# A change to a kernel

A Trainium2 kernel in raw Bass. Each change is traced through the code before it is run; then its result is given, and at the end why.

## The inputs

From the reference program:

~~~python
D_MODEL = 1024
BATCH = 1
SEQ = 256
DEPTH = 2
MEM_LEN = 256
N_BRANCHES = 4
MIX_WIDTH = D_MODEL // N_BRANCHES
HEAD_DIM = 64
MIX_HEADS = MIX_WIDTH // HEAD_DIM
NSA_CMP_LEN = 32
NSA_CMP_STRIDE = 16
NSA_SLC_LEN = 64
NSA_TOP_N = 8
NSA_WINDOW = 512
Q_BLOCK = 128
FORCE_BONUS = 1e4
N_BUCKETS = 32
MAX_DISTANCE = 128
RET_CHUNK = 128
ROPE_BASE = 10000.0
RET_NORM_EPS = 1e-5
RWKV_DECAY_LORA = 32
RWKV_AAA_LORA = 32
RWKV_GATE_LORA = 64
RWKV_GN_EPS = 64e-5
RWKV_SIZES = (MIX_WIDTH, MIX_WIDTH, MIX_WIDTH, RWKV_DECAY_LORA, RWKV_AAA_LORA, RWKV_GATE_LORA)
RWKV_COLS = sum(RWKV_SIZES)
CONV_WIDTH = 3
XA_HEADS = 4
XA_HEAD_DIM = D_MODEL // XA_HEADS
D_FF = 4 * D_MODEL
IN_SIZES = (MIX_WIDTH, 6 * HEAD_DIM, 3 * MIX_HEADS, 4 * MIX_WIDTH, RWKV_COLS, 3 * MIX_WIDTH, N_BRANCHES * D_MODEL)
IN_COLS = sum(IN_SIZES)
RMS_EPS = 1e-6
NEG_INF = -1e30
DEPTH_2 = 1
D_MIX = D_MODEL
SB_HEAD_DIM = 64
D_SB = D_MIX // 2
SB_HEADS = D_SB // SB_HEAD_DIM
BLOCK_Q = 128
LRU_BLOCKS = 4
def setup_inputs(seed=0):
    out = dict(first_inputs(seed))
    for name, value in second_inputs(seed + 1).items():
        if name != "x":
            out[name + "_2"] = value
    return out
def setup_inputs(seed=0):
    import zlib
    import numpy as np
    out = dict(_drawn_inputs(seed))
    spreads = {}
    factors = {'nsa_cmp_pe': 4.692,
     'ret_norm_g': 5.121,
     'rwkv_w2': 3.081,
     'rwkv_a0': 2.768,
     'rwkv_k_k': 5.525,
     'rwkv_k_a': 4.495,
     'rwkv_ln_g': 5.468,
     'rwkv_ln_b': 5.367,
     'ln_xa_pre': 2.763,
     'ln_xa_post': 2.814,
     'ln_mlp_pre': 2.766,
     'ln_mlp_post': 2.922,
     'q_norm_g_2': 8.0,
     'k_norm_g_2': 6.375,
     'lru_conv_b_2': 6.573,
     'lru_wa_2': 2.692,
     'lru_ba_2': 22.869,
     'lru_bx_2': 8.0,
     'conf_dw_b_2': 5.305,
     'conf_ln_g_2': 4.628,
     'conf_ln_b_2': 64.0,
     'conf_pw_b_2': 6.47,
     'norm2_g_2': 4.125}
    for name, (base, spread) in spreads.items():
        noise = np.random.default_rng([zlib.crc32(name.encode()), seed]).standard_normal(out[name].shape)
        drawn = base * np.exp(spread * noise) if base else spread * noise
        out[name] = jnp.asarray(drawn.astype(out[name].dtype))
    for name, factor in factors.items():
        out[name] = (out[name] * factor).astype(out[name].dtype)
    return out
~~~

## The kernel

This version passes the check below. Parts that the changes do not touch are left out, as marked.

~~~python
import math
from contextlib import ExitStack
import numpy as np
import concourse.bass as bass
from concourse import mybir
F32 = mybir.dt.float32
FR = mybir.dt.float32r
ALU = mybir.AluOpType
ACT = mybir.ActivationFunctionType
AX = mybir.AxisListType
MUL, ADD, SUB, MAX = ALU.mult, ALU.add, ALU.subtract, ALU.max
RING = 5
UNIT = 2048
ARENA = 17600
# ... lines 15 to 36 left out
def shape_constants():
    c = np.zeros((128, SHAPE_COLS.n), np.float32)
    once = np.zeros((128, ONCE_COLS.n), np.float32)
    def put(name, a):
        arr, cols = (c, SHAPE_COLS) if name in SHAPE_COLS.at else (once, ONCE_COLS)
        o, n = cols.at[name]
        arr[:a.shape[0], o:o + n] = a
# ... lines 44 to 47 left out
    rot = np.zeros((128, 128), np.float32)
# ... lines 49 to 63 left out
    half = 32
# ... lines 65 to 70 left out
    lev = np.zeros((128, 7, 128), np.float32)
# ... lines 72 to 82 left out
    dec = np.zeros((128, 4, 384), np.float64)
# ... lines 84 to 89 left out
    for nm, v in (("eps6", 1e-6), ("eps5", 1e-5), ("eps64", 64e-5)):
        put(nm, np.full((128, 1), v, np.float32))
    return c, once
def in_columns():
    q = list(range(0, 256))
    kc, vc, ks, vs, kw, vw = [list(range(256 + 64 * i, 320 + 64 * i)) for i in range(6)]
# ... lines 96 to 108 left out
    big, wide, half = [(8, 256)] * 2, [(4, 512)] * 2, [(2, 1024)] * 2
    out = []
    for _ in range(2):
# ... lines 112 to 116 left out
class Stream:
    def __init__(self, key):
        self.key, self.n, self.ops = key, 0, []
    def put(self, fn, deps, inc=True):
        self.ops.append((tuple(d for d in deps if d is not None), fn, inc))
        if inc:
            self.n += 1
        return (self.key, self.n)
# ... lines 125 to 135 left out
    def run(self, eng, sems, ops, seen):
        for deps, fn, inc in ops:
            need = {}
            for k, v in deps:
                need[k] = max(need.get(k, 0), v)
            for k, v in need.items():
                if seen.get(k, 0) < v:
                    eng.wait_ge(sems[k], v)
                    seen[k] = v
            if fn is None:
                continue
# ... lines 147 to 153 stand in the diff
            return ctx.enter_context(nc.sbuf_tensor(name, [128, n], F32))
        ring = sb("ring", RING * UNIT)
        cst = sb("cst", SHAPE_COLS.n)
        par = sb("par", PAR_COLS.n)
        X = sb("resid", 2048)
        hl = ctx.enter_context(nc.sbuf_tensor("hl", [128, 3 * 4096], FR))
        ht = ctx.enter_context(nc.sbuf_tensor("ht", [128, 4096], FR))
        ax = ctx.enter_context(nc.sbuf_tensor("ax", [128, 4096], FR))
        arena = sb("arena", ARENA)
        psum = ctx.enter_context(nc.psum_tensor("psum", [128, 8, 512], F32))
        P, A, V, G, S, D = (Stream(k) for k in "PAVGSD")
        sems = {k: ctx.enter_context(nc.semaphore(f"s_{k}")) for k in "PAVGSD"}
        dma_n = {}
        def dma(stream, key, dst, src, deps=()):
            if key not in sems:
                sems[key] = ctx.enter_context(nc.semaphore(f"s_{key}"))
                dma_n[key] = 0
            dma_n[key] = dma_n.get(key, 0) + 16
            sem = sems[key]
            stream.put(lambda e: e.dma_start(dst, src).then_inc(sem, 16), deps, inc=False)
            return (key, dma_n[key])
        def C(name):
            o, n = SHAPE_COLS.at[name]
            return cst[:, o:o + n]
# ... lines 178 to 184 left out
        def vt(o, a, b, op, *deps):
            return V.put(lambda e: e.tensor_tensor(o, a, b, op), (V.now(), *deps))
        def vs(o, a, s1, s2, op0, op1, *deps):
            if s2 is None:
                return V.put(lambda e: e.tensor_scalar(o, a, s1, None, op0), (V.now(), *deps))
            return V.put(lambda e: e.tensor_scalar(o, a, s1, s2, op0, op1), (V.now(), *deps))
        def vst(o, a, s, b, op0, op1, *deps):
            return V.put(lambda e: e.scalar_tensor_tensor(out=o, in0=a, scalar=s, in1=b, op0=op0, op1=op1),
                         (V.now(), *deps))
        def vc(o, a, *deps):
            return V.put(lambda e: e.tensor_copy(o, a), (V.now(), *deps))
        def vr(o, a, op, *deps):
            return V.put(lambda e: e.tensor_reduce(o, a, AX.X, op), (V.now(), *deps))
        def vrec(o, a, *deps):
            return V.put(lambda e: e.reciprocal(o, a), (V.now(), *deps))
        def vset(o, v, *deps):
            return V.put(lambda e: e.memset(o, v), (V.now(), *deps))
        def act(o, a, f, *deps, bias=0.0, scale=1.0, acc=None):
            if acc is None:
                return A.put(lambda e: e.activation(o, a, f, bias=bias, scale=scale), (A.now(), *deps))
            return A.put(lambda e: e.activation(o, a, f, bias=bias, scale=scale, accum_out=acc), (A.now(), *deps))
        def ac(o, a, *deps):
            return A.put(lambda e: e.activation(o, a, ACT.Copy), (A.now(), *deps))
        def mm(o, pairs, *deps, start=True, stop=True, skip=False):
            n = len(pairs)
            for i, (a, b) in enumerate(pairs):
                tok = P.put(lambda e, a=a, b=b, i=i: e.matmul(o, a, b, start=start and i == 0,
                                                              stop=stop and i == n - 1, skip_group_check=skip),
                            deps if i == 0 else (), inc=i == n - 1)
            return tok
        def tr(o, a, *deps):
            return P.put(lambda e: e.transpose(o, a, C("ident")), deps)
        free = [(i, None) for i in range(8)]
        def bank():
            return free.pop(0)
        def give(b, tok):
            free.append((b, tok))
# ... lines 222 to 224 left out
        def fetch(n, slot, *deps):
# ... lines 226 to 229 left out
            dst = slot[:, 0:k * w]
# ... lines 231 to 233 left out
        def split():
# ... lines 235 to 239 left out
            raw = slot[:, 0:n]
            hi, lo = hl[:, 4096 * s:4096 * s + n], hl[:, 4096 * s + 2048:4096 * s + 2048 + n]
# ... lines 242 to 253 left out
        def mm3(o, ops, *deps, start=True, stop=True):
            pairs = []
            for (ah, al_), (bh, bl) in ops:
                pairs += [(ah, bh), (ah, bl), (al_, bh)]
            return mm(o, pairs, *deps, start=start, stop=stop)
        def cut(dst, src, *deps):
            a = ac(dst[0], src, *deps)
            return vt(dst[1], src, dst[0].bitcast(F32), SUB, a)
        ar = {"n": 0}
        def al(*dims):
            n = int(np.prod(dims))
            o = ar["n"]
            ar["n"] += n
            ar["m"] = max(ar.get("m", 0), ar["n"])
            v = arena[:, o:o + n]
            if len(dims) == 2:
                v = v.rearrange("p (a b) -> p a b", a=dims[0])
            if len(dims) == 3:
                v = v.rearrange("p (a b c) -> p a b c", a=dims[0], b=dims[1])
            return v
        def again(ap, c):
            dims = "p a b -> p (a b)"
# ... lines 276 to 282 stand in the diff
            if name in dbg:
                t = dma(D, "dbg", dbg[name], ap, [q.now() for q in (P, A, V, G)])
                for q in (P, A, V, G):
                    q.put(None, (t,), inc=False)
        t_cst = dma(A, "c0", cst[:, :], CS)
        t_par = dma(A, "c1", par[:, :], PR)
        Xv = X[:, :].rearrange("p (t d) -> p t d", t=2)
        t_x = dma(A, "c2", Xv, x_in.rearrange("b (t p) d -> p (b t) d", t=2))
        def pair8(t):
            return tuple(t[:, 2048 * i:2048 * i + 2048].rearrange("p (k t) -> p k t", k=8) for i in range(2))
        hTv, axv = pair8(ht), pair8(ax)
        causal, onehot = al(384), al(512)
        t_once = dma(A, "c4", arena[:, 0:896], CO[:, 0:896])
        for q in (P, A, V, G):
            q.put(None, (t_cst, t_par, t_x, t_once), inc=False)
        def rsq(o, a, scale, eps, *deps):
            t = act(o, a, ACT.Sqrt, *deps, bias=C(eps), scale=scale)
            return vrec(o, o, t)
        def norm_T(src, dst, gname, junk, rs, xn, full=None):
            for t in range(2):
                a = act(junk, src[:, t, :], ACT.Square, V.now(), acc=rs[:, t:t + 1])
# ... lines 304 to 319 left out
        def post_add(banks, gb, tgb, toks, rs, tmp):
            for t in range(2):
                for j in range(2):
                    a = act(tmp[:, 0:512], psum[:, banks[t][j], :], ACT.Square, toks[t][j], V.now(),
                            acc=rs[:, 2 * t + j:2 * t + j + 1])
# ... lines 325 to 345 left out
        def proj(rhs, *deps):
            wh, wl, tw = unit()
            b, r = bank()
            for q in range(wh.shape[2] // 128):
                cs = slice(128 * q, 128 * q + 128)
                tok = mm3(psum[:, b, 256 * q:256 * q + 256],
                          [((wh[:, k, cs], wl[:, k, cs]), (rhs[0][:, k, :], rhs[1][:, k, :])) for k in range(8)],
                          r, tw, *deps)
            done(tok)
            return b, tok
        def proj_rows(rhs, *deps):
            wh, wl, tw = unit()
            b, r = bank()
            w = wh.shape[2]
            for t in range(2):
                ts = slice(128 * t, 128 * t + 128)
                tok = mm3(psum[:, b, 256 * t:256 * t + w],
                          [((rhs[0][:, k, ts], rhs[1][:, k, ts]), (wh[:, k, :], wl[:, k, :])) for k in range(8)],
                          r, tw, *deps)
            done(tok)
            return b, tok
        def kview(w, k=8):
            return w.rearrange("p (k n) -> p k n", k=k)
        def half(b, q=None):
            v = psum[:, b, :].rearrange("p (q n) -> p q n", q=2)
            return v if q is None else v[:, q, :]
# ... lines 372 to 378 left out
        def head_norm(o, eps, cen, sqb, rb, *deps):
            b, r = bank()
            p = mm(psum[:, b, :], [(C("bones"), o.rearrange("p a b -> p (a b)"))], r, *deps)
            v = vst(cen, half(b), -1.0 / 64, o, MUL, ADD, p)
            give(b, v)
            head_stats(cen, eps, 1.0 / 64, sqb, rb)
            return vt(cen, cen, rb, MUL)
        def gpost(l, i):
            gbt = al(1024)
            return gbt, dma(D, "gb", gbt, GB[l * 3 + i:l * 3 + i + 1, :].broadcast_to([128, 1024]))
# ... lines 389 to 393 left out
        a = ac(rowb[0:4, :], psum[0:4, b, :], p)
        give(b, a)
        t1 = dma(D, "hk", scratch, rowb[0:4, :], (a,))
        hank = al(4, 384)
        t2 = dma(D, "hk", hank, bass.AP(tensor=scratch.tensor, offset=0, ap=[[1, 128], [512, 4], [1, 384]]), (t1,))
        bm = al(4, 384)
        for h in range(4):
            b, r = bank()
            p = mm(psum[:, b, 0:384], [(C("rev"), hank[:, h, :])], r, t2)
# ... lines 403 to 417 stand in the diff
            t_bm = dma(D, "bm", bm, bias_d, (t_bias,))
            cw = al(32, 128)
            t_cw = dma(D, "cw", cw.rearrange("p a b -> p (a b)"), CW[l])
            kcT, ksT, kwT = al(256), al(256), al(256)
            b, tok = proj(hTv, th)
            for h in range(4):
                e = 64 * (h % 2)
                a = ac(qz[e:e + 64, h, :], half(b, h // 2)[e:e + 64, :], tok, z0)
            tq = a
            give(b, a)
            b, tok = proj(hTv)
            tkc = ac(kcT, half(b, 0), tok)
            tks = ac(ksT, half(b, 1))
            give(b, tks)
            b, tok = proj(hTv)
            tkw = ac(kwT, half(b, 0), tok)
            give(b, tkw)
            vg = al(2, 140)
            b, tok = proj_rows(hTv)
            tvg = ac(vg, half(b)[:, :, 0:140], tok)
            give(b, tvg)
            gt = al(2, 12)
            a = act(gt, vg[:, :, 128:140], ACT.Tanh, scale=0.5)
            tg = vs(gt, gt, 0.5, 0.5, MUL, ADD, a)
            gtv = gt.rearrange("p t (h b) -> p t h b", b=3)
            Xc = al(32, 15)
            pe = R(f"pe{l}")
            for q in range(2):
                tx = vt(Xc[:, 16 * q:16 * q + 16, :], kcT[:, 16 * q:16 * q + 240].rearrange("p (n l) -> p l n", l=16),
                        pe[:, 16 * q:16 * q + 16].unsqueeze(2).broadcast_to([128, 16, 15]), ADD, tkc)
            kcmp = al(16)
            b, r = bank()
            tok = mm(psum[:, b, 0:15], [(cw[0:64, i, :], Xc[0:64, i, :]) for i in range(32)], r, t_cw, tx)
            tkcmp = ac(kcmp[:, 0:15], psum[:, b, 0:15], tok)
            give(b, tkcmp)
            VB = al(4, 64)
            z1 = vset(VB.rearrange("p a b -> p (a b)"), 0.0)
            b, r = bank()
            tok = mm(psum[0:15, b, 0:64], [(Xc[64:128, i, :], cw[64:128, i, 0:64]) for i in range(32)], r)
# ... lines 457 to 462 stand in the diff
                o = 31 + 128 * (1 - t)
                vc(BC[:, 4 * t:4 * t + 4, :], bm[:, :, o:o + 16 * 14 + 1:16], t_bm)
            zc = vset(Sc.rearrange("p a b -> p (a b)"), 0.0)
            b, r = bank()
            for t in range(2):
                for h in range(4):
                    tok = mm(psum[:, b, 32 * (4 * t + h):32 * (4 * t + h) + 15],
                             [(qz[:, h, 128 * t:128 * t + 128], kcmp[:, 0:15])], r, tkcmp, tq)
            pc = psum[:, b, 0:256].rearrange("p (a n) -> p a n", n=32)[:, :, 0:15]
            Sv = Sc[:, :, 0:15]
            v = vst(Sv, pc, 0.125, BC, MUL, ADD, tok)
            give(b, v)
            vr(st[:, :, 0:1], Sv, MAX)
            v = vt(Sv, Sv, st[:, :, 0:1].broadcast_to([128, 8, 15]), SUB)
            a = act(Sv, Sv, ACT.Exp, v)
            vr(st[:, :, 1:2], Sv, ADD, a)
            vrec(st[:, :, 1:2], st[:, :, 1:2])
            for t in range(2):
                vst(st[:, 4 * t:4 * t + 4, 1:2], gtv[:, t, :, 0:1], C("rowf")[:, t:t + 1], st[:, 4 * t:4 * t + 4, 1:2],
                    MUL, MUL)
            v = vt(Sv, Sv, st[:, :, 1:2].broadcast_to([128, 8, 15]), MUL)
            pcT = al(2, 128)
            b, r = bank()
            for t in range(2):
                tok = tr(psum[:, b, 128 * t:128 * t + 128], Sc[:, 4 * t:4 * t + 4, :].rearrange("p a b -> p (a b)"), r, v)
# ... lines 488 to 526 stand in the diff
                    for e in range(2):
                        h = 2 * j + e
# ... lines 529 to 553 stand in the diff
                if i == 0:
                    for h in range(4):
                        e = 64 * (h % 2)
# ... lines 557 to 571 stand in the diff
                j = h // 2
                mm(psum[:, b, 0:256], [(rk[:, j, 0:128], rq[:, h, :])], r, tk, tq)
# ... lines 574 to 579 stand in the diff
                for e in range(2):
                    h = 2 * j + e
                    o = psum[64 * e:64 * e + 64, b, :]
                    mm(o[:, 0:128], [(rv[:, 0, 64 * h:64 * h + 64], att[:, h, 0:128])], r, v, trv)
                    tok = mm(o[:, 128:256], [(rv[:, 0, 64 * h:64 * h + 64], att[:, h, 128:256]),
# ... lines 585 to 590 stand in the diff
                v = vs(cen[:, j, :], cen[:, j, :], R(f"ret_g{l}")[:, j:j + 1], 0.5, MUL, MUL)
# ... lines 592 to 604 stand in the diff
                v = vst(zf[:, i, :], zf[:, i, :], R(f"mu{l}")[:, i:i + 1], zr[:, i, 1:257], MUL, ADD)
            r_, k_, v_, lo = zf[:, 0:2, :], zf[:, 2:4, :], zf[:, 4:6, :], zf[:, 6, :]
            ar["n"] = base
            lor = al(256)
            a = act(lor[0:32, :], lo[0:32, :], ACT.Tanh, v)
            a = ac(lor[32:64, :], lo[32:64, :])
            a = act(lor[64:128, :], lo[64:128, :], ACT.Tanh, scale=0.5)
            v = vs(lor[64:128, :], lor[64:128, :], 0.5, 0.5, MUL, ADD, a)
            lw, aa, gg = al(2, 256), al(2, 256), al(2, 256)
            hb = al(4)
            ar["n"] = base + 7 * 257 + 7 * 256
            vs(hb[:, 0:2], R(f"w0{l}"), 0.5, None, MUL, None)
            vh = vs(hb[:, 2:4], R(f"a0{l}"), 0.5, None, MUL, None)
            for nm, dst, rws in (("w2", lw, slice(0, 32)), ("a2", aa, slice(32, 64)), ("g2", gg, slice(64, 128))):
                b, r = bank()
                for j in range(2):
                    tok = mm(psum[:, b, 256 * j:256 * j + 256], [(R(f"lora{l}")[rws, 128 * j:128 * j + 128], lor[rws, :])], r, v)
                if nm == "g2":
                    a = ac(dst, half(b), tok)
                else:
                    o = 0 if nm == "w2" else 2
# ... lines 626 to 631 stand in the diff
            kk, t1_, t2_ = al(2, 256), al(2, 256), al(2, 256)
            for j in range(2):
                vs(kk[:, j, :], k_[:, j, :], R(f"k_k{l}")[:, j:j + 1], None, MUL, None)
            v = vt(t1_, kk, kk, MUL)
            b, r = bank()
            p = mm(psum[:, b, :], [(C("bones"), t1_.rearrange("p a b -> p (a b)"))], v, r)
            a = act(t2_, half(b), ACT.Sqrt, p)
            give(b, a)
# ... lines 640 to 645 stand in the diff
                vs(t1_[:, j, :], t1_[:, j, :], R(f"k_a{l}")[:, j:j + 1], None, MUL, None)
            vst(k2, t1_, 1.0, k_, ADD, MUL)
            vt(t1_, r_, k2, MUL)
            for j in range(2):
                v = vs(t1_[:, j, :], t1_[:, j, :], R(f"r_k{l}")[:, j:j + 1], None, MUL, None)
            b, r = bank()
            p = mm(psum[:, b, :], [(C("bones"), t1_.rearrange("p a b -> p (a b)"))], v, r)
# ... lines 653 to 658 stand in the diff
                V.put(lambda e, i=i: e.tensor_tensor_scan(cl[:, i, :], one, lwc[:, i, :], 0.0, MUL, ADD), (V.now(),))
            mid = al(4, 8)
            vs(mid[:, :, 0:1], cl[:, :, 63:64], 1.0, None, MUL, None)
            vt(mid[:, :, 1:2], cl[:, :, 127:128], mid[:, :, 0:1], SUB)
            vc(mid[:, :, 2:3], cl[:, :, 127:128])
            v = vt(cl, cl, mid[:, :, 0:1].broadcast_to([128, 4, 128]), SUB)
            Ep, Em, Eq = al(4, 128), al(4, 128), al(4, 128)
            act(Ep, cl, ACT.Exp, v)
            a = act(Em, cl, ACT.Exp, scale=-1.0)
            v = vt(cl, cl, lwc, SUB, a)
            act(Eq, cl, ACT.Exp, v)
            a = act(mid[:, :, 3:6], mid[:, :, 0:3], ACT.Exp)
            f4 = "p j (c n) -> p (j c) n"
            aPz, rPz = al(4, 256), al(4, 256)
            vset(aPz.rearrange("p a b -> p (a b)"), 0.0)
            vset(rPz.rearrange("p a b -> p (a b)"), 0.0)
            aP, rP, bP, kP = al(2, 256), al(2, 256), al(2, 256), al(2, 256)
            vst(aP.rearrange(f4, c=2), kk.rearrange(f4, c=2), -1.0, Eq, MUL, MUL, a)
            vt(rP.rearrange(f4, c=2), r_.rearrange(f4, c=2), Ep, MUL)
            vt(t1_, kk, aa, MUL)
            vt(bP.rearrange(f4, c=2), t1_.rearrange(f4, c=2), Em, MUL)
            vt(kP.rearrange(f4, c=2), k2.rearrange(f4, c=2), Em, MUL)
            for h in range(4):
# ... lines 682 to 687 stand in the diff
                for c in range(2):
                    for j in range(2):
                        tok = tr(psum[:, b, 256 * c + 128 * j:256 * c + 128 * j + 128],
                                 src[:, j, 128 * c:128 * c + 128], r, v)
                tm[nm] = al(2, 256)
                a = ac(tm[nm], half(b), tok)
                give(b, a)
            t_tm = a
            M = {}
            for c in range(2):
                for nm, lt, rt_, mk in (("ab", bP, aPz, "s_lt_t"), ("ak", kP, aPz, "s_lt_t"),
                                        ("rb", bP, rPz, "s_le_t"), ("rk", kP, rPz, "s_le_t")):
                    b, r = bank()
# ... lines 701 to 708 stand in the diff
            T, TT, U, Am = {}, {}, {}, {}
            for c in range(2):
                T[c], TT[c] = again(aPz, c), again(rPz, c)
                U[c], Am[c] = again((bP, kP)[c], 0), again((kk, k2)[c], 0)
                for h in range(4):
# ... lines 714 to 741 stand in the diff
                b, r = bank()
                if c:
                    for j in range(2):
                        v = vs(Mm[:, j, :], Ms[:, j, :], midv[:, j, c, 3:4], None, MUL, None)
                for j in range(2):
                    o = psum[:, b, 128 * j:128 * j + 128]
                    if c:
                        mm(o, [(aP[:, j, cs], Mm[:, j, :])], r, v, stop=False, skip=True)
                    for e in range(2):
                        h = 2 * j + e
                        tok = mm(o[:, 64 * e:64 * e + 64], [(M["ak", c][:, h, :], tm["v"][:, c, 64 * h:64 * h + 64])],
                                 r, t_tm, v, start=not c, skip=True)
                a = ac(Rb, psum[:, b, 0:256], tok)
                give(b, a)
                b, r = bank()
                for h in range(4):
                    tok = mm(psum[:, b, 64 * h:64 * h + 64], [(TT[c][:, h, :], Rb[:, 64 * h:64 * h + 64])], r, a, tT_[c])
                a = ac(Ub, psum[:, b, 0:256], tok)
                give(b, a)
                b, r = bank()
                for j in range(2):
                    o = psum[:, b, 128 * j:128 * j + 128]
                    if c:
                        mm(o, [(Mm[:, j, :], rP[:, j, cs])], r, v, stop=False, skip=True)
                    for e in range(2):
                        h = 2 * j + e
                        tok = mm(o[64 * e:64 * e + 64, :], [(Ub[:, 64 * h:64 * h + 64], M["rb", c][:, h, :]),
                                                            (tm["v"][:, c, 64 * h:64 * h + 64], M["rk", c][:, h, :])],
                                 r, a, start=not c, skip=True)
                a2 = ac(yT[:, :, cs], psum[:, b, 0:256].rearrange("p (a n) -> p a n", a=2), tok)
                give(b, a2)
                if c == 0:
                    b, r = bank()
                    for j in range(2):
                        js = slice(128 * j, 128 * j + 128)
                        tok = mm(psum[:, b, js], [(tm["b"][:, c, js], Ub[:, js]), (tm["k"][:, c, js], tm["v"][:, c, js])],
                                 r, a)
                    for j in range(2):
                        v = vst(Ms[:, j, :], psum[:, b, 128 * j:128 * j + 128], midv[:, j, c, 4:5], C("bdiag"),
                                MUL, MUL, tok)
                    give(b, v)
            head_norm(yT, "eps64", t1_, t2_, Ep.rearrange("p (a c) b -> p a (c b)", a=2), a2)
            for j in range(2):
                vs(t1_[:, j, :], t1_[:, j, :], R(f"ln_g{l}")[:, j:j + 1], R(f"ln_b{l}")[:, j:j + 1], MUL, ADD)
# ... lines 786 to 802 stand in the diff
                for k in (1, 2):
                    vst(xt[:, j, :], u[:, j, k:k + 256], cv[:, 2 * k + j:2 * k + j + 1], xt[:, j, :], MUL, ADD)
# ... lines 805 to 814 stand in the diff
                wh, wl, tw = unit()
                for jj in range(4):
                    b, r = bank()
                    for q in range(2):
                        cs = slice(256 * jj + 128 * q, 256 * jj + 128 * q + 128)
                        tok = mm3(half(b, q), [((wh[:, k, cs], wl[:, k, cs]), (oT[m][0][:, k, :], oT[m][1][:, k, :]))
# ... lines 821 to 827 stand in the diff
                    if m == 3:
                        v = vs(dst, dst, 0.5, None, MUL, None)
                        v = cut(tuple(x[:, 2 * jj:2 * jj + 2, :] for x in hTv), dst, v)
                done(tok)
            banks, toks = tok_out(hTv, v)
            gb, tgb = gpost(l, 0)
            rs, tmp = al(8), al(1024)
            post_add(banks, gb, tgb, toks, rs, tmp)
# ... lines 836 to 839 left out
            th = norm_T(Xv, hTv, f"g_xa{l}", junk, rs, xn)
            ar["n"] = 0
            mem_s, junk2, rs2 = al(2, 1024), al(1024), al(8)
            tm_ = dma(D, "mem", mem_s, mem_in.rearrange("b (t p) d -> p (b t) d", t=2), (th, P.now(), A.now()))
            V.put(None, (tm_,), inc=False)
            A.put(None, (tm_,), inc=False)
            vmn = norm_T(mem_s, axv, f"g_mem{l}", junk2, rs2, mem_s)
            qx, kx, vx = al(8, 256), al(8, 256), al(2, 1024)
            for dst, rhs, dep in ((qx, hTv, th), (kx, axv, vmn)):
                for g in range(4):
                    b, tok = proj(rhs, dep)
                    a = ac(dst[:, 2 * g:2 * g + 2, :], half(b), tok, V.now())
# ... lines 852 to 857 left out
            for t in range(2):
                for hp in range(2):
# ... lines 860 to 867 left out
                    for e in range(2):
                        aa_ = act(pr[:, i + e, :], half(b, e), ACT.Exp, v, bias=f[:, i + e, 1:2], scale=1.0 / 16,
                                  acc=f[:, i + e, 2:3])
# ... lines 871 to 889 left out
            gb, tgb = gpost(l, 1)
# ... lines 891 to 900 left out
            acc = [[bank() for _ in range(2)] for _ in range(2)]
# ... lines 902 to 928 left out
            gb, tgb = gpost(l, 2)
# ... lines 930 to 943 left out
        base = ar["n"]
# ... lines 945 to 949 left out
        sqb, rb = al(2, 256), al(2, 256)
# ... lines 951 to 972 left out
        for dst, f_ in ((zx[:, :, 3:259], None), (xg, None), (cvl, None), (cgt, ACT.Tanh)):
# ... lines 974 to 980 left out
        for hg in range(4):
# ... lines 982 to 984 left out
            ab = al(2, 384)
# ... lines 986 to 1044 left out
        for nm, dst, o in (("wa", t1, 0), ("wx", t2, 2)):
# ... lines 1046 to 1169 left out
        tok = mm(psum[:, b, 64:96], [(C("ones"), mk_[:, 0, :]), (C("ones"), mk_[:, 1, :])])
# ... lines 1171 to 1177 left out
        keep = ({q: q.n for q in (P, A, V, G, S, D)}, list(free), dict(wr), dict(landed), dict(ready),
                dict(dma_n), ar["n"], list(hl_free))
        common = {q: q.ops for q in (P, A, V, G, S, D)}
        def begin():
            for q in (P, A, V, G, S, D):
                q.n, q.ops = keep[0][q], []
            free[:] = keep[1]
            wr.update(keep[2])
            landed.clear()
            landed.update(keep[3])
            ready.clear()
            ready.update(keep[4])
            dma_n.clear()
            dma_n.update(keep[5])
            ar["n"] = keep[6]
            hl_free[:] = keep[7]
        def finish(tok, after):
            for q in (P, A, V, G):
# ... lines 1196 to 1202 stand in the diff
        for q in (P, A, V, G, S, D):
            q.paths = []
        begin()
        acc = [[bank() for _ in range(2)] for _ in range(2)]
        tacc = [[None] * 2 for _ in range(2)]
        OH = [al(2, 128) for _ in range(2)]
        OG = [al(2, 128) for _ in range(2)]
# ... lines 1210 to 1216 left out
        SE = [al(2, 128) for _ in range(2)]
        tx, ty, t_read, t_at = {}, {}, {}, {}
        def gather(p):
            i = p % 2
            for t in range(2):
                for e in range(2):
                    x_ = posm[:, t, 2 * p + e:2 * p + e + 1]
                    v = vs(OH[i][:, t, CAP * e:CAP * e + CAP], C("iota"), x_, None, ALU.is_equal, None,
                           t_read.get(("oh", p - 2)))
# ... lines 1226 to 1321 left out
        def expert_in(e):
# ... lines 1323 to 1328 left out
            for i in (0, 2):
                b2, tok = proj(hTv)
# ... lines 1331 to 1360 left out
        def _(eng):
            S.play(eng, sems, flag[0:1, :], t_flag)
        @block.gpsimd
        def _(eng):
            D.play(eng, sems, flag[0:1, :], t_flag)
        @block.scalar
        def _(eng):
            A.play(eng, sems, flag[0:1, :], t_flag)
        @block.tensor
        def _(eng):
            P.play(eng, sems, flag[0:1, :], t_flag)
        @block.vector
        def _(eng):
# ... lines 1374 to 1379 left out
    def put(name, a, r0=0):
        c, cols = (c1, PAR_COLS) if name in PAR_COLS.at else (c2, PAR2_COLS)
        o, n = cols.at[name]
        a = np.asarray(a)
        c[r0:r0 + a.shape[0], o:o + n] = a.reshape(a.shape[0], -1)
    for l in range(2):
        for nm, src in (("g_mix", "ln_mix_pre"), ("g_xa", "ln_xa_pre"), ("g_mem", "ln_mem"), ("g_mlp", "ln_mlp_pre")):
# ... lines 1387 to 1390 left out
        for nm, src in (("ret_g", "ret_norm_g"), ("w0", "rwkv_w0"), ("a0", "rwkv_a0"), ("k_k", "rwkv_k_k"),
                        ("k_a", "rwkv_k_a"), ("r_k", "rwkv_r_k"), ("ln_g", "rwkv_ln_g"), ("ln_b", "rwkv_ln_b")):
# ... lines 1393 to 1396 left out
    put("g1", tiles(i["norm1_g_2"][0], 8))
# ... lines 1398 to 1402 left out
    for nm, src in (("wa", "lru_wa_2"), ("wx", "lru_wx_2")):
# ... lines 1404 to 1409 left out
    put("bx", tiles(i["lru_bx_2"][0], 2))
# ... lines 1411 to 1467 left out
def kernel(**inputs):
# ... lines 1469 to 1471 left out
    cs, co = shape_constants()
    w, cw = pack_weights(i)
    p1, p2 = pack_params(i)
    arrays = {"W": w, "CW": cw, "CS": cs, "CO": co, "PR": p1, "PR2": p2,
              "GB": np.stack([i[n][l] for l in range(2) for n in ("ln_mix_post", "ln_xa_post", "ln_mlp_post")]),
              "x": i["x"], "mem": i["mem"]}
    nc = _bacc.Bacc("TRN2", target_bir_lowering=False, num_devices=1)
    aps = {k: nc.dram_tensor(k, v.shape, F32, kind="ExternalInput").ap() for k, v in arrays.items()}
# ... lines 1480 to 1486 stand in the diff
~~~

## The check

Each version is built for the chip and then run in the instruction-level simulator with its race detector on. The run must end, and the outputs must be finite and agree with the reference within bounds. A version can fail by a data race, a semaphore race, a deadlock, NaN or inf, wrong values, a read of memory that it has not written, or a refusal by the build. The simulator fills memory that was never written with NaN and refuses most reads of bytes that still belong to an earlier tile.

## Change 1, to the kernel above

~~~diff
--- before.py
+++ after.py
@@ -147,7 +147,7 @@
             ins = fn(eng)
             if inc:
                 ins.then_inc(sems[self.key], 1)
-def build(nc, W, CW, CS, CO, PR, PR2, GB, x_in, mem_in, out, scratch, bias_d, dbg):
+def build(nc, W, CW, CS, CO, PR, PR2, GB, x_in, mem_in, out, scratch, bias_d, gate_d, dbg):
     ctx = ExitStack()
     with ctx:
         def sb(name, n):
@@ -276,7 +276,7 @@
             return ap.rearrange(dims)[:, 512 * c:512 * c + 512].rearrange("p (h n) -> p h n", h=4)
         def barrier(*more):
             toks = [q.now() for q in (P, A, V, G)] + list(more)
-            for q in (P, A, V, G, D):
+            for q in (A, V, D):
                 q.put(None, toks, inc=False)
             ar["n"] = 0
         def dump(name, ap):
@@ -403,15 +403,63 @@
             v = vt(bm[:, h, :], psum[:, b, 0:384], causal, ADD, p)
             give(b, v)
         t_bias = dma(D, "hk", bias_d, bm, (v,))
+        t_gl = []
         for l in range(2):
             barrier(t_bias)
             oT = [tuple(ax[:, 1024 * m + 512 * i:1024 * m + 512 * i + 512].rearrange("p (j n) -> p j n", j=2)
                         for i in range(2)) for m in range(4)]
-            base = ar["n"]
+            base = 0
             junk, rs, xn = al(1024), al(8), al(2, 1024)
             th = norm_T(Xv, hTv, f"g_mix{l}", junk, rs, xn)
             barrier()
-            ar["n"] = base
+            zr = al(7, 257)
+            raw, gs, gth, rv = al(4, 256), al(2, 256), al(2, 256), al(2, 256)
+            lower = ar["n"]
+            ar["n"] = ARENA - 2564
+            bc, u = al(4, 256), al(2, 258)
+            stg = [al(2, 256) for _ in range(2)]
+            ar["n"] = lower
+            vset(zr[:, :, 0:1], 0.0)
+            todo, got, sent = [], {}, {}
+            def f_raw(i):
+                b, tok = proj(hTv)
+                got["raw", i] = ac(raw[:, i:i + 2, :], half(b), tok)
+                give(b, got["raw", i])
+            def f_g():
+                b, tok = proj(hTv)
+                a = act(gth, half(b), ACT.Tanh, tok, scale=0.5)
+                v = vst(gs, gth, 1.0, half(b), ADD, MUL, a)
+                give(b, v)
+            def f_v():
+                b, tok = proj_rows(hTv)
+                got["rv"] = ac(rv, half(b), tok)
+                give(b, got["rv"])
+            def f_zr(i):
+                b, tok = proj(hTv)
+                m = min(2, 7 - i)
+                got["zr"] = ac(zr[:, i:i + m, 1:257], half(b)[:, 0:m, :], tok)
+                give(b, got["zr"])
+            def f_bc(i):
+                b, tok = proj(hTv)
+                got["bc"] = ac(bc[:, i:i + 2, :], half(b), tok)
+                give(b, got["bc"])
+            def f_u():
+                b, tok = proj(hTv)
+                v = vt(u[:, :, 2:258], half(b), bc[:, 2:4, :], MUL, tok, got["bc"])
+                give(b, v)
+            def f_gate(g):
+                b, tok = proj(hTv)
+                a = act(stg[g % 2], half(b), ACT.Tanh, tok, sent.get(g - 2), scale=0.5)
+                give(b, a)
+                sent[g] = dma(D, f"g{g % 2}", gate_d[:, 512 * g:512 * g + 512],
+                              stg[g % 2].rearrange("p a b -> p (a b)"), (a, *t_gl))
+            todo += [(f_raw, 0), (f_raw, 2), (f_g,), (f_v,)] + [(f_zr, i) for i in (0, 2, 4, 6)]
+            todo += [(f_bc, 0), (f_bc, 2), (f_u,)] + [(f_gate, g) for g in range(16)]
+            def fill(n, keep=0):
+                while n and len(todo) > keep:
+                    f_, *arg = todo.pop(0)
+                    f_(*arg)
+                    n -= 1
             qz = al(4, 256)
             z0 = vset(qz.rearrange("p a b -> p (a b)"), 0.0)
             bm = al(4, 384)
@@ -457,6 +505,28 @@
             for h in range(4):
                 tVB = ac(VB[32 * h:32 * h + 15, h, :], psum[0:15, b, 0:64], tok, z1)
             give(b, tVB)
+            probs = {}
+            for br, kT, tk in ((1, ksT, tks), (2, kwT, tkw)):
+                for t in range(2):
+                    nk = 128 * (t + 1)
+                    Sp, f = al(4, nk), al(4, 4)
+                    for hp in range(2):
+                        b, r = bank()
+                        for e in range(2):
+                            h = 2 * hp + e
+                            tok = mm(psum[:, b, 256 * e:256 * e + nk], [(qz[:, h, 128 * t:128 * t + 128], kT[:, 0:nk])],
+                                     r, tk, tq)
+                        mo = 128 * (1 - t)
+                        sv = Sp[:, 2 * hp:2 * hp + 2, :]
+                        v = vst(sv, half(b)[:, :, 0:nk], 0.125, bm[:, 2 * hp:2 * hp + 2, mo:mo + nk], MUL, ADD, tok, t_bm)
+                        give(b, v)
+                        vr(f[:, 2 * hp:2 * hp + 2, 0:1], sv, MAX)
+                        v = vs(f[:, 2 * hp:2 * hp + 2, 1:2], f[:, 2 * hp:2 * hp + 2, 0:1], -1.0, None, MUL, None)
+                        for e in range(2):
+                            h = 2 * hp + e
+                            a = act(Sp[:, h, :], Sp[:, h, :], ACT.Exp, v, bias=f[:, h, 1:2], acc=f[:, h, 2:3])
+                    probs[br, t] = (Sp, f, a)
+                    fill(1, 19 + 4)
             BC, Sc = al(8, 15), al(8, 32)
             st = al(8, 4)
             for t in range(2):
@@ -488,39 +558,21 @@
             tpc = ac(pcT, psum[:, b, 0:256].rearrange("p (a n) -> p a n", a=2), tok)
             give(b, tpc)
             pT = {}
-            tT = []
-            for br, kT, tk in ((1, ksT, tks), (2, kwT, tkw)):
-                for t in range(2):
-                    nk = 128 * (t + 1)
-                    Sp = al(4, nk)
-                    f = al(4, 4)
-                    for hp in range(2):
-                        b, r = bank()
-                        for e in range(2):
-                            h = 2 * hp + e
-                            tok = mm(psum[:, b, 256 * e:256 * e + nk], [(qz[:, h, 128 * t:128 * t + 128], kT[:, 0:nk])],
-                                     r, tk)
-                        mo = 128 * (1 - t)
-                        sv = Sp[:, 2 * hp:2 * hp + 2, :]
-                        v = vst(sv, half(b)[:, :, 0:nk], 0.125, bm[:, 2 * hp:2 * hp + 2, mo:mo + nk], MUL, ADD, tok)
-                        give(b, v)
-                        vr(f[:, 2 * hp:2 * hp + 2, 0:1], sv, MAX)
-                        v = vs(f[:, 2 * hp:2 * hp + 2, 1:2], f[:, 2 * hp:2 * hp + 2, 0:1], -1.0, None, MUL, None)
-                        for e in range(2):
-                            h = 2 * hp + e
-                            a = act(Sp[:, h, :], Sp[:, h, :], ACT.Exp, v, bias=f[:, h, 1:2], acc=f[:, h, 2:3])
-                    vrec(f[:, :, 3:4], f[:, :, 2:3], a)
-                    vt(f[:, :, 3:4], f[:, :, 3:4], gtv[:, t, :, br:br + 1], MUL)
-                    v = vt(Sp, Sp, f[:, :, 3:4].broadcast_to([128, 4, nk]), MUL)
-                    for kc in range(t + 1):
-                        b, r = bank()
-                        for h in range(4):
-                            tok = tr(psum[:, b, 128 * h:128 * h + 128], Sp[:, h, 128 * kc:128 * kc + 128], r, v)
-                        pt = al(4, 128)
-                        a = ac(pt, psum[:, b, :].rearrange("p (h n) -> p h n", h=4), tok)
-                        give(b, a)
-                        pT[br, t, kc] = pt
-                        tT.append(a)
+            spare = cw.rearrange("p a b -> p (a b)")
+            for n, (br, t) in enumerate(((1, 0), (1, 1), (2, 0), (2, 1))):
+                nk = 128 * (t + 1)
+                Sp, f, a = probs[br, t]
+                vrec(f[:, :, 3:4], f[:, :, 2:3], a)
+                vt(f[:, :, 3:4], f[:, :, 3:4], gtv[:, t, :, br:br + 1], MUL)
+                v = vt(Sp, Sp, f[:, :, 3:4].broadcast_to([128, 4, nk]), MUL)
+                for kc in range(t + 1):
+                    b, r = bank()
+                    for h in range(4):
+                        tok = tr(psum[:, b, 128 * h:128 * h + 128], Sp[:, h, 128 * kc:128 * kc + 128], r, v)
+                    pt = spare[:, 512 * len(pT):512 * len(pT) + 512].rearrange("p (h n) -> p h n", h=4)
+                    t_pt = ac(pt, psum[:, b, :].rearrange("p (h n) -> p h n", h=4), tok)
+                    give(b, t_pt)
+                    pT[br, t, kc] = pt
             for j in range(2):
                 b, r = bank()
                 for t in range(2):
@@ -529,25 +581,22 @@
                         pairs = [(vg[:, kc, 64 * (br - 1):64 * br], pT[br, t, kc][:, h, :])
                                  for br in (1, 2) for kc in range(t + 1)]
                         pairs.append((VB[:, h, :], pcT[:, t, :]))
-                        tok = mm(psum[64 * e:64 * e + 64, b, 128 * t:128 * t + 128], pairs, r, tT[-1], tVB)
+                        tok = mm(psum[64 * e:64 * e + 64, b, 128 * t:128 * t + 128], pairs, r, t_pt, tVB, tpc)
                 v = cut((oT[0][0][:, j, :], oT[0][1][:, j, :]), psum[:, b, 0:256], tok)
                 give(b, v)
             toT = [v, None, None, None]
             barrier()
-            ar["n"] = base
+            ar["n"] = lower
             dec = al(4, 384)
             t_dec = dma(D, "dec", dec, CO[:, 896:896 + 1536].rearrange("p (h n) -> p h n", h=4))
             cs_ = al(2, 256)
-            t_cs = dma(D, "dec", cs_, CO[:, 2432:2944].rearrange("p (h n) -> p h n", h=2))
-            raw, rq = al(4, 256), al(4, 256)
-            rk, tmp4 = al(2, 256), al(2, 256)
+            t_cs = dma(D, "cs", cs_, CO[:, 2432:2944].rearrange("p (h n) -> p h n", h=2))
+            rq, rk, tmp4 = al(4, 256), al(2, 256), al(2, 256)
             z0 = vset(rq.rearrange("p a b -> p (a b)"), 0.0)
+            fill(4, 19 + 4)
             for i in (0, 2):
-                b, tok = proj(hTv)
-                a = ac(raw[:, i:i + 2, :], half(b), tok)
-                give(b, a)
                 b2, r2 = bank()
-                p = mm(psum[:, b2, :], [(C("rot"), raw[:, i:i + 2, :].rearrange("p a b -> p (a b)"))], a, r2)
+                p = mm(psum[:, b2, :], [(C("rot"), raw[:, i:i + 2, :].rearrange("p a b -> p (a b)"))], got["raw", i], r2)
                 v = vt(tmp4, half(b2), cs_[:, 1:2, :].broadcast_to([128, 2, 256]), MUL, p, t_cs)
                 give(b2, v)
                 vt(raw[:, i:i + 2, :], raw[:, i:i + 2, :], cs_[:, 0:1, :].broadcast_to([128, 2, 256]), MUL, p)
@@ -557,15 +606,8 @@
                         tq = vt(rq[e:e + 64, h, :], raw[e:e + 64, h // 2, :], tmp4[e:e + 64, h // 2, :], ADD)
                 else:
                     tk = vt(rk, raw[:, i:i + 2, :], tmp4, ADD)
-            gs, gth = al(2, 256), al(2, 256)
-            b, tok = proj(hTv)
-            a = act(gth, half(b), ACT.Tanh, tok, scale=0.5)
-            v = vst(gs, gth, 1.0, half(b), ADD, MUL, a)
-            give(b, v)
-            rv = al(2, 256)
-            b, tok = proj_rows(hTv)
-            trv = ac(rv, half(b), tok)
-            give(b, trv)
+            fill(2, 19)
+            trv = got["rv"]
             att = al(4, 384)
             for h in range(4):
                 b, r = bank()
@@ -574,6 +616,7 @@
                 tok = mm(psum[:, b, 256:384], [(rk[:, j, 128:256], rq[:, h, 128:256])])
                 v = vt(att[:, h, :], psum[:, b, 0:384], dec[:, h, :], MUL, tok, t_dec)
                 give(b, v)
+            fill(1, 19)
             ro, cen, sqb, rb = al(2, 256), al(2, 256), al(2, 256), al(2, 256)
             for j in range(2):
                 b, r = bank()
@@ -585,6 +628,7 @@
                                              (rv[:, 1, 64 * h:64 * h + 64], att[:, h, 256:384])])
                 a = ac(ro[:, j, :], psum[:, b, 0:256], tok)
                 give(b, a)
+            fill(1, 19)
             head_norm(ro, "eps5", cen, sqb, rb, a)
             vt(cen, cen, gs, MUL)
             for j in range(2):
@@ -592,13 +636,9 @@
             toT[1] = cut(oT[1], cen, v)
             barrier()
             ar["n"] = base
-            zr = al(7, 257)
-            vset(zr[:, :, 0:1], 0.0)
-            for i in (0, 2, 4, 6):
-                b, tok = proj(hTv)
-                m = min(2, 7 - i)
-                a = ac(zr[:, i:i + m, 1:257], half(b)[:, 0:m, :], tok)
-                give(b, a)
+            fill(4, 19)
+            al(7, 257)
+            a = got["zr"]
             zf = al(7, 256)
             vt(zf, zr[:, :, 0:256], zr[:, :, 1:257], SUB, a)
             for i in range(7):
@@ -626,6 +666,7 @@
                     for j in range(2):
                         a = act(dst[:, j, :], half(b, j), ACT.Tanh, tok, vh, scale=0.5, bias=hb[:, o + j:o + j + 1])
                 give(b, a)
+            fill(1, 16)
             ce = 0.5 * math.exp(-0.5)
             vs(lw, lw, -ce, -ce, MUL, ADD, a)
             vs(aa, aa, 0.5, 0.5, MUL, ADD)
@@ -640,6 +681,7 @@
             vs(t2_, t2_, 1e-12, None, MAX, None, a)
             vrec(t2_, t2_)
             vt(kk, kk, t2_, MUL)
+            fill(1, 16)
             k2 = al(2, 256)
             vs(t1_, aa, -1.0, None, ADD, None)
             for j in range(2):
@@ -653,6 +695,7 @@
             bon = al(2, 256)
             v = vt(bon, half(b), v_, MUL, p)
             give(b, v)
+            fill(2)
             cl, one = al(4, 128), C("ones")
             lwc = lw.rearrange("p j (c n) -> p (j c) n", c=2)
             for i in range(4):
@@ -682,6 +725,7 @@
                 e = 64 * (h % 2)
                 vc(aPz[e:e + 64, h, :], aP[e:e + 64, h // 2, :])
                 v = vc(rPz[e:e + 64, h, :], rP[e:e + 64, h // 2, :])
+            fill(2)
             tm = {}
             for nm, src in (("b", bP), ("k", kP), ("v", v_)):
                 b, r = bank()
@@ -701,8 +745,8 @@
                     for h in range(4):
                         tok = mm(psum[:, b, 128 * h:128 * h + 128],
                                  [(lt[:, h // 2, 128 * c:128 * c + 128], rt_[:, h, 128 * c:128 * c + 128])], r, v)
-                    M[nm, c] = again({("ab", 0): lw, ("ab", 1): aa, ("ak", 0): Eq, ("ak", 1): cl}[nm, c], 0) \
-                        if nm in ("ab", "ak") else al(4, 128)
+                    M[nm, c] = again({("ab", 0): lw, ("ab", 1): aa, ("ak", 0): Eq, ("ak", 1): cl, ("rb", 0): Em,
+                                      ("rb", 1): r_, ("rk", 0): t2_, ("rk", 1): k_}[nm, c], 0)
                     vv = vt(M[nm, c], psum[:, b, :].rearrange("p (h n) -> p h n", h=4),
                             C(mk).unsqueeze(1).broadcast_to([128, 4, 128]), MUL, tok)
                     give(b, vv)
@@ -714,28 +758,42 @@
                     vc(T[c][:, h, :], C("ident"))
                     v = vc(TT[c][:, h, :], C("ident"))
             tT_ = [v, v]
+            hn = "p (h n) -> p h n"
             for i in range(7):
+                lev = C("lev")[:, 128 * i:128 * i + 128]
+                ta, bu, bx = [None] * 2, {}, {}
                 for c in range(2):
-                    lev = C("lev")[:, 128 * i:128 * i + 128]
                     va = vt(Am[c], M["ab", c], lev.unsqueeze(1).broadcast_to([128, 4, 128]), MUL)
                     b, r = bank()
                     for h in range(4):
                         tok = mm(psum[:, b, 128 * h:128 * h + 128], [(Am[c][:, h, :], T[c][:, h, :])], r, va, tT_[c])
-                    a = ac(U[c], psum[:, b, :].rearrange("p (h n) -> p h n", h=4), tok)
-                    give(b, a)
+                    bu[c] = (b, tok)
+                for c in range(2):
+                    b, tok = bu[c]
+                    ta[c] = ac(U[c], psum[:, b, :].rearrange(hn, h=4), tok)
+                    give(b, ta[c])
+                fill(1)
+                for c in range(2):
                     b, r = bank()
                     for h in range(4):
-                        tok = mm(psum[:, b, 128 * h:128 * h + 128], [(U[c][:, h, :], TT[c][:, h, :])], r, a)
+                        tok = mm(psum[:, b, 128 * h:128 * h + 128], [(U[c][:, h, :], TT[c][:, h, :])], r, ta[c])
+                    b2 = None
                     if i < 6:
                         b2, r2 = bank()
                         for h in range(4):
                             tok = mm(psum[:, b2, 128 * h:128 * h + 128], [(TT[c][:, h, :], U[c][:, h, :])], r2)
-                        v = vt(T[c], T[c], psum[:, b2, :].rearrange("p (h n) -> p h n", h=4), ADD, tok)
+                    bx[c] = (b, b2, tok)
+                for c in range(2):
+                    b, b2, tok = bx[c]
+                    if i < 6:
+                        v = vt(T[c], T[c], psum[:, b2, :].rearrange(hn, h=4), ADD, tok)
                         give(b2, v)
-                    v = vt(TT[c], TT[c], psum[:, b, :].rearrange("p (h n) -> p h n", h=4), ADD, tok)
+                    v = vt(TT[c], TT[c], psum[:, b, :].rearrange(hn, h=4), ADD, tok)
                     give(b, v)
                     tT_[c] = v
-            Ms, Mm, Rb, Ub, yT = al(2, 128), al(2, 128), al(256), al(256), al(2, 256)
+                fill(1)
+            Ms, Rb = lor.rearrange("p (a b) -> p a b", a=2), lo
+            Mm, Ub, yT = al(2, 128), al(256), al(2, 256)
             midv = mid.rearrange("p (j c) n -> p j c n", c=2)
             for c in range(2):
                 cs = slice(128 * c, 128 * c + 128)
@@ -786,17 +844,10 @@
             vt(t1_, t1_, bon, ADD)
             v = vt(t1_, t1_, gg, MUL)
             toT[2] = cut(oT[2], t1_, v)
+            fill(19)
             barrier()
-            ar["n"] = base
-            bc, xt, u = al(4, 256), al(2, 256), al(2, 258)
+            xt = al(2, 256)
             vset(u[:, :, 0:2], 0.0)
-            for i in (0, 2):
-                b, tok = proj(hTv)
-                a = ac(bc[:, i:i + 2, :], half(b), tok)
-                give(b, a)
-            b, tok = proj(hTv)
-            v = vt(u[:, :, 2:258], half(b), bc[:, 2:4, :], MUL, tok, a)
-            give(b, v)
             cv = R(f"conv{l}")
             for j in range(2):
                 vs(xt[:, j, :], u[:, j, 0:256], cv[:, j:j + 1], None, MUL, None)
@@ -805,10 +856,10 @@
             v = vt(xt, xt, bc[:, 0:2, :], MUL)
             toT[3] = cut(oT[3], xt, v)
             Gt = al(32, 256)
-            for g in range(16):
-                b, tok = proj(hTv)
-                ag = act(Gt[:, 2 * g:2 * g + 2, :], half(b), ACT.Tanh, tok, scale=0.5)
-                give(b, ag)
+            for m in range(4):
+                got["gl", m] = dma(D, f"gl{m}", Gt[:, 8 * m:8 * m + 8, :].rearrange("p a b -> p (a b)"),
+                                      gate_d[:, 2048 * m:2048 * m + 2048], (sent[14], sent[15]))
+            t_gl = [got["gl", m] for m in range(4)]
             mg = al(8, 256)
             mtm = al(2, 256)
             for m in range(4):
@@ -821,7 +872,7 @@
                                                for k in range(2)], r, tw, *toT)
                     gsl = Gt[:, 8 * m + 2 * jj:8 * m + 2 * jj + 2, :]
                     dst = mg[:, 2 * jj:2 * jj + 2, :]
-                    v = vst(mtm if m else dst, gsl, 1.0, half(b), ADD, MUL, tok, ag)
+                    v = vst(mtm if m else dst, gsl, 1.0, half(b), ADD, MUL, tok, got["gl", m])
                     give(b, v)
                     if m:
                         v = vt(dst, dst, mtm, ADD)
@@ -1196,7 +1247,7 @@
                 q.put(None, (tok,) if q is A else (), inc=False)
             t_out = dma(A, "out", out.rearrange("b (t p) d -> p (b t) d", t=2), Xv, (tok,))
             A.put(None, (t_out,), inc=False)
-            D.put(None, [(k, dma_n[k]) for k in ("hk", "gb", "dec", "bm", "cw", "mem", "p2", "dbg") if k in dma_n], inc=False)
+            D.put(None, [(k, dma_n[k]) for k in ("hk", "gb", "dec", "bm", "cw", "mem", "p2", "cs", "g0", "g1", "gl0", "gl1", "gl2", "gl3", "dbg") if k in dma_n], inc=False)
             assert wr["unit"] == len(units), (wr["unit"], len(units))
             for q in (P, A, V, G, S, D):
                 q.paths.append(q.ops)
@@ -1480,7 +1531,8 @@
     out = nc.dram_tensor("out", (1, 256, 1024), F32, kind="ExternalOutput").ap()
     scratch = nc.dram_tensor("scratch", (4, 512), F32, kind="Internal").ap()
     bias_d = nc.dram_tensor("bias_d", (128, 4, 384), F32, kind="Internal").ap()
+    gate_d = nc.dram_tensor("gate_d", (128, 8192), F32, kind="Internal").ap()
     dbg = {k: nc.dram_tensor(f"dbg_{k}", (128, n), F32, kind="ExternalOutput").ap() for k, n in DEBUG.items()}
-    build(nc, aps["W"], aps["CW"], aps["CS"], aps["CO"], aps["PR"], aps["PR2"], aps["GB"], aps["x"], aps["mem"], out, scratch, bias_d, dbg)
+    build(nc, aps["W"], aps["CW"], aps["CS"], aps["CO"], aps["PR"], aps["PR2"], aps["GB"], aps["x"], aps["mem"], out, scratch, bias_d, gate_d, dbg)
     r = _run(nc, [arrays], core_ids=[0])
     return r.results[0]["out"]
~~~

### Trace

1. Hunks in order.
- `build` gains `gate_d`.
- `barrier` now puts its waits on `(A, V, D)` only; the tokens still cover P, A, V, G.
- Layer head: `zr, raw, gs, gth, rv` at the bottom of the arena; `bc, u, stg` at `ARENA - 2564`; queue `todo`; `fill`.
- Score loops move ahead of `BC`, results kept in `probs`; `pT` goes into `cw`'s bytes.
- Retention and RWKV lose their `proj` calls and gain `fill`; `t_cs` gets key "cs".
- `M` "rb"/"rk" go into `Em, r_, t2_, k_`; `Ms`, `Rb` into `lor`, `lo`; the level loop is split by phase.
- The conv part loses its projections; `Gt` is loaded from DRAM through keys gl0 to gl3.
- The final D wait and `gate_d`'s declaration.

2. Does `todo` keep the weight order? Removed order: raw 0, raw 2, g, v, four zr, bc 0, bc 2, u, 16 gates. `todo` has the same order, 27 entries. `fill(1, 23)` four times: raw 0, raw 2, g, v, leaving 23. `fill(4, 23)` does nothing. `fill(2, 19)`, `fill(1, 19)`, `fill(1, 19)`: four zr, leaving 19. `fill(1, 16)` twice: bc 0, bc 2, leaving 17. `fill(2)`: u, gate 0. `fill(2)`: gates 1, 2, leaving 13. The seven levels offer 14 pops; gates 3 to 15 take 13. Every consumer (`got["raw", i]`, `gs`, `got["rv"]`, `got["zr"]`, `u`, `sent[15]`) comes after its producer in the trace.

3. Do the closures see the right names? `raw, gs, gth, rv, zr, bc, u, stg` are not rebound in the printed lines of a layer before their use. The helpers' `a, b, tok, v, m` are local, so the outer `v` and `a` survive a `fill`. `t_gl` is `[]` in layer 0 and the four gl tokens in layer 1.

4. Space at the bottom. zr 1799, raw 1024, gs, gth, rv 512 each: `lower` = 4359. Top: 17600 − 2564 = 15036; bc 1024, u 516, stg 1024 end exactly at 17600.
Attention: 4359 + qz 1024 + bm 1536 + cw 4096 + kT 768 + vg 280 + gt 24 + Xc 480 + kcmp 16 + VB 256 = 12839; Sp and f 3136 gives 15975; BC, Sc, st, pcT 664 gives 16639. That is below 17600 but enters `bc`, `u` and the first 63 words of `stg[0]`. Is any of these written in attention? No: bc, u and the gates are first filled in RWKV, behind two barriers on A and V.
Retention ends at 12039.

5. In RWKV the top region is live. From 3591: kk, t1_, t2_ to 5127; k2 5639; bon 6151; cl 6663; mid 6695; Ep, Em, Eq 8231; aPz, rPz 10279; aP, rP, bP, kP 12327; three `tm` 13863; Mm 14119, Ub 14375, yT 14887. That leaves 149 columns under 15036, so a concurrent `f_bc`, `f_u` or `f_gate` touches none of it. `zf` overlies raw and gs, whose readers the preceding barrier covers.

6. Reused tiles for `M`. Em's last readers are bP and kP on V. `r_`: the `rP` line, V. `t2_`: `vt(kk, kk, t2_, MUL)`, V. `k_`: k2's `vst`, V. The writer is V as well, with its own `V.now()` wait. `v_` (zf 4:6) is not reused. Later `head_norm` writes `t2_`, after `a2`, a token beyond P's last read of `M["rk", 0]`. `lor` as `Ms`: P's lora reads precede the `tok` that `vst` waits for. `lo` as `Rb`: A read it earlier, and A writes it.

7. P no longer waits at barriers. Which P reads lose an order?
- Scores: `r, tk, tq` now names `tq`, whose A ops wait `z0`.
- Output mm: `t_pt, tVB, tpc`; `vg` was written by A before `t_pt`, and each A op waits for its predecessors through `A.now()`.
- Rot: `got["raw", i]`. Retention: `tk, tq`, then `v, trv`.
- lora: `v` follows `a`. M: `v`. Merge: `*toT`, each V token having waited on A's half.
- Gate projections read `hTv` under the first `th`.

PSUM is kept by `r` from `bank()`; in `f_g` both engines read, and the released token `v` waits for `a`. Overwrites by A, V or D still wait for P, since the tokens include P and TensorE's matmuls complete in program order by the Trainium skill's TensorE page.

8. `spare` over `cw`: six tiles × 512 = 3072 of 4096. P's `cw` reads precede the transposes whose `tok` A waits for, so the overwrite is ordered.

9. Level loop. For i = 0: two banks held, released through `ta`; fill takes one; then four banks (two at i = 6, where `b2` is None). Eight suffice. `T[c]` is updated after the `tok` of the last mm on that c; `U[c]` is rewritten after a later P token. Could the interleaving deadlock? Every printed dependency names an op earlier in trace order and each queue follows that order, so no cycle appears.

10. Gate DMAs. g0 and g1 have one DMA in flight each, since `f_gate` waits `sent.get(g - 2)` before overwriting `stg`. Eight DMAs per key and layer give 128, and `sent[14], sent[15]` mean all have landed, matching the full-count rule of the Trainium skill's DMA page. Columns 512g match `Gt[2g:2g+2]`; 2048m matches `8m:8m+8`. Layer 1's first gate write waits `t_gl`; its `stg` write is ordered by D's wait on sent, gl's landing, V's wait, then a barrier. Separate "cs" and "dec" remove a shared count.

11. Conv and merge: `u[:, :, 0:2]` is set before its reads. `hTv` is rewritten at m = 3, after a barrier behind every gate projection, which `fill(19)` guarantees. The Gt DMAs sit behind D's barrier wait.

12. Cross-attention, MLP and the second block also lose P's barrier wait, and many of their mm dependency lists are left out, for example those around the p2 parameters. Nothing printed shows a missing order there.

13. Weighing: no fault follows from the printed lines. The riskiest access is `f_bc` writing column 15036 while RWKV tiles are live, closed by yT ending at 14887. The remaining doubt is an unseen P read that relied on the old barrier, which would show as a data race. The forecast is a pass.

Verdict before the run: it passes the check (chance of passing: 80 in 100).

### Result

The version passed the check.

## Why change 1 passed

A near version failed with a semaphore race:

~~~text
SemaphoreRace: DVE (I-29513) waits for semaphore $121 s_gl >= 16, which can be met by Pool (I-1798) (incremented it to 16) and also by Pool (I-1801) (incremented it to 64): on hardware the wait may pass after either.
~~~

From that version to this one:

~~~diff
--- before.py
+++ after.py
@@ -404,5 +404,5 @@
             give(b, v)
         t_bias = dma(D, "hk", bias_d, bm, (v,))
-        t_gl = None
+        t_gl = []
         for l in range(2):
             barrier(t_bias)
@@ -453,5 +453,5 @@
                 give(b, a)
                 sent[g] = dma(D, f"g{g % 2}", gate_d[:, 512 * g:512 * g + 512],
-                              stg[g % 2].rearrange("p a b -> p (a b)"), (a, t_gl))
+                              stg[g % 2].rearrange("p a b -> p (a b)"), (a, *t_gl))
             todo += [(f_raw, 0), (f_raw, 2), (f_g,), (f_v,)] + [(f_zr, i) for i in (0, 2, 4, 6)]
             todo += [(f_bc, 0), (f_bc, 2), (f_u,)] + [(f_gate, g) for g in range(16)]
@@ -591,5 +591,5 @@
             t_dec = dma(D, "dec", dec, CO[:, 896:896 + 1536].rearrange("p (h n) -> p h n", h=4))
             cs_ = al(2, 256)
-            t_cs = dma(D, "dec", cs_, CO[:, 2432:2944].rearrange("p (h n) -> p h n", h=2))
+            t_cs = dma(D, "cs", cs_, CO[:, 2432:2944].rearrange("p (h n) -> p h n", h=2))
             rq, rk, tmp4 = al(4, 256), al(2, 256), al(2, 256)
             z0 = vset(rq.rearrange("p a b -> p (a b)"), 0.0)
@@ -858,7 +858,7 @@
             Gt = al(32, 256)
             for m in range(4):
-                t_gl = dma(D, "gl", Gt[:, 8 * m:8 * m + 8, :].rearrange("p a b -> p (a b)"),
-                           gate_d[:, 2048 * m:2048 * m + 2048], (sent[14], sent[15]))
-                got["gl", m] = t_gl
+                got["gl", m] = dma(D, f"gl{m}", Gt[:, 8 * m:8 * m + 8, :].rearrange("p a b -> p (a b)"),
+                                      gate_d[:, 2048 * m:2048 * m + 2048], (sent[14], sent[15]))
+            t_gl = [got["gl", m] for m in range(4)]
             mg = al(8, 256)
             mtm = al(2, 256)
@@ -1248,5 +1248,5 @@
             t_out = dma(A, "out", out.rearrange("b (t p) d -> p (b t) d", t=2), Xv, (tok,))
             A.put(None, (t_out,), inc=False)
-            D.put(None, [(k, dma_n[k]) for k in ("hk", "gb", "dec", "bm", "cw", "mem", "p2", "g0", "g1", "gl", "dbg") if k in dma_n], inc=False)
+            D.put(None, [(k, dma_n[k]) for k in ("hk", "gb", "dec", "bm", "cw", "mem", "p2", "cs", "g0", "g1", "gl0", "gl1", "gl2", "gl3", "dbg") if k in dma_n], inc=False)
             assert wr["unit"] == len(units), (wr["unit"], len(units))
             for q in (P, A, V, G, S, D):
~~~

The easiest place to break is the reload of the gates. Four DMAs bring quarters of `gate_d` into `Gt`, each waiting only for `(sent[14], sent[15])`, so all four can be in flight together. V's `vst` for branch m needs quarter m alone and waits on `got["gl", m]`.

The line that keeps this right is `got["gl", m] = dma(D, f"gl{m}", ...)`: each transfer has its own semaphore, so 16 can only mean that this quarter has landed. In layer 1 each key goes on to 32, behind the barrier.

The near version put all four on "gl", with targets 16, 32, 48 and 64 in layer 0. The message shows it: DVE's wait for `s_gl >= 16` can be met by Pool (I-1798), which raised it to 16, and by Pool (I-1801), which raised it to 64. A count of 16 then names no quarter. The rule is in the message, and the Trainium skill's DMA page agrees: engines finish independently, so DMAs that are in flight together and waited for one by one need one semaphore each.

With four keys, `t_gl` becomes a list. It starts as `[]`, is spread as `(a, *t_gl)` so that layer 1's gate writes wait for every quarter's read, and the final D wait names gl0 to gl3.

On a chip. No chip run of this version is shown, and a pass in the simulator leaves that open.

The trace in hindsight. The forecast was right. Step 10 came nearest: it checked one DMA in flight on g0 and g1 and the full-count rule, but never said that the four gl loads fly together or that `f"gl{m}"` is what separates them. Step 13 named `f_bc` at column 15036 as the riskiest access instead; that sum holds, with yT ending at 14887.

Step 12 rested on left-out lines; the pass settles that doubt for the simulator only, and only on the path that this run executed.

To carry over. When a change issues several DMAs back to back and consumes them one by one, check that each has its own semaphore, that the consumer's first wait is for the total of all of them, or that each increment a wait does not count is ordered after that wait or after the increments it counts.
